# A change to a kernel

A Trainium2 kernel in Tile. Each change is traced through the code before it is run; then its result is given, and at the end why.

## The inputs

From the reference program:

~~~python
D_MODEL = 1024
BATCH = 1
SEQ = 256
DEPTH = 1
DEC_BATCH = 1
DEC_SEQ = 1024
PAST_LEN = 128
BRANCH_WIDTH = D_MODEL // 2
N_BRANCH = 4
SSD_HEAD_DIM = 64
SSD_HEADS = BRANCH_WIDTH // SSD_HEAD_DIM
SSD_GROUPS = 2
SSD_STATE = 64
SSD_CONV = 5
SSD_CHUNK = 128
SSD_CONV_CH = BRANCH_WIDTH + 2 * SSD_GROUPS * SSD_STATE
POOL_WINDOWS = (2, 4, 8, 16)
POOL_GROUPS = 4
POOL_GROUP_DIM = BRANCH_WIDTH // POOL_GROUPS
SGU_CHUNK = 128
SGU_GROUPS = 4
SGU_GROUP_DIM = BRANCH_WIDTH // SGU_GROUPS
GLA_HEADS = 4
GLA_KEY_DIM = 64
GLA_VAL_DIM = BRANCH_WIDTH // GLA_HEADS
GLA_GATE_RANK = 16
GLA_GATE_NORMALIZER = 16.0
GLA_CHUNK = 64
D_FF = 4 * D_MODEL
RMS_EPS = 1e-6
COL_SIZES = (BRANCH_WIDTH, SSD_CONV_CH, 2 * SSD_HEADS,
             BRANCH_WIDTH,
             BRANCH_WIDTH, BRANCH_WIDTH,
             GLA_HEADS * GLA_KEY_DIM, GLA_HEADS * GLA_KEY_DIM,
             BRANCH_WIDTH, BRANCH_WIDTH, 2 * GLA_GATE_RANK,
             N_BRANCH * D_MODEL)
~~~

## The kernel

This version passes the check below.

~~~python
from contextlib import ExitStack
import numpy as np
import concourse.bass as bass
import concourse.tile as tile
from concourse import mybir
from concourse._compat import with_exitstack
F32 = mybir.dt.float32
F32R = mybir.dt.float32r
U32 = mybir.dt.uint32
AF = mybir.ActivationFunctionType
ALU = mybir.AluOpType
AX = mybir.AxisListType
D = 1024
NTOK = 1280
NT = 10
CH = ((0, 256), (256, 512), (768, 512))
CT = ((0, 2), (2, 4), (6, 4))
SEQS = ((0, 2), (2, 10))
EPS = 1e-6
DFF = 4096
TCKW = dict()
EARLY = (0,)
ORDER = (0, 2, 1, 3)
GK_FILL = 4
SSD_FILL = (5, 5, 14)
GLA_FILL = (1.5, 16, 2, 4, 2, 7)
SGU_FILL = (15, 2, 4)
SMALL = {}
_off = 0
for _n, _w in (("conv_w", 30), ("conv_b", 6), ("dt_bias", 16), ("a_log", 16), ("ssd_d", 8),
               ("pool_scale", 4), ("gla_b", 4), ("gla_norm", 4)):
    SMALL[_n] = (_off, _w)
    _off += _w
NSMALL = _off
ROWS = {}
_off = 0
for _n, _w in (("mix_pre", 1024), ("mix_post", 1024), ("ffn_pre", 1024), ("ffn_post", 1024),
               ("ssd_norm", 512), ("sgu_norm", 512), ("sgu_b", 512)):
    ROWS[_n] = (_off, _w)
    _off += _w
NROWS = _off
Z_U = 0
XBC_U = Z_U + 8
MISC_U = XBC_U + 12
Q_U = MISC_U + 2
K_U = Q_U + 4
V_U = K_U + 4
R_U = V_U + 8
SV_U = R_U + 8
SU_U = SV_U + 8
PL_U = SU_U + 8
GATE_U = PL_U + 8
BR_U = GATE_U + 64
OUT_U = BR_U + 32
FF1_U = OUT_U + 16
FF2_U = FF1_U + 64
NUNITS = FF2_U + 64
@with_exitstack
def encoder_kernel(ctx, tc, x, wu, small, rows, w2, sguw, poolw, consts, y):
    nc = tc.nc
    PS = bass.MemoryType.PSUM
    PE, ACT, DVE, POOL, SP = nc.tensor, nc.scalar, nc.vector, nc.gpsimd, nc.sync
    def pool(name, bufs=1, **kw):
        return tc.alloc_tile_pool(name=name, bufs=bufs, reuse_waits="tile", **kw)
    dram = ctx.enter_context(tc.tile_pool(name="dram", bufs=1, space=bass.MemoryType.DRAM))
    cp = pool("const")
    hp = pool("h8")
    wp = pool("w")
    pmm = pool("pmm", space=PS)
    pmx = pool("pmx", space=PS)
    def mm_ps():
        return pmm.tile([128, 512], F32, tag="mm", name="mm", bufs=4)
    def mx_ps():
        return pmx.tile([128, 512], F32, tag="mx", name="mx", bufs=4)
    cst = cp.tile([128, 4, 128], F32, name="cst")
    SP.dma_start(out=cst, in_=consts)
    ident, maskf, maskb, ones = (cst[:, i, :] for i in range(4))
    sm = cp.tile([128, NSMALL], F32, name="sm")
    SP.dma_start(out=sm, in_=small)
    mh = cp.tile([128, 16], F32, name="mh")
    POOL.memset(mh, -0.5)
    def smv(name):
        o, w = SMALL[name]
        return sm[:, o:o + w]
    def row(name):
        o, w = ROWS[name]
        return rows[0, o:o + w].partition_broadcast(128)
    def rstd_of(p, ss, n, count, eps, name):
        ms = p.tile([128, n], F32, tag=name + "ms", name=name + "ms", bufs=2)
        DVE.tensor_scalar(out=ms, in0=ss, scalar1=1.0 / count, scalar2=eps, op0=ALU.mult, op1=ALU.add)
        rs = p.tile([128, n], F32, tag=name + "rs", name=name + "rs", bufs=2)
        POOL.tensor_tensor(out=rs, in0=ms, in1=mh[:, 0:n], op=ALU.pow)
        return rs
    def wload(u, hi=None, lo=None):
        raw = wp.tile([128, 512], F32, tag="raw", name="raw", bufs=3)
        SP.dma_start(out=raw, in_=wu[u])
        if hi is None:
            hi = wp.tile([128, 512], F32R, tag="w", name="whi", bufs=16)
            lo = wp.tile([128, 512], F32R, tag="w", name="wlo", bufs=16)
        ACT.copy(out=hi, in_=raw)
        DVE.tensor_tensor(out=lo, in0=raw, in1=hi.bitcast(F32), op=ALU.subtract)
        return hi, lo
    class WA:
        def __init__(self, u0, nk):
            self.nk = nk
            self.u = [wload(u0 + i) for i in range(nk // 4)]
        def get(self, p, k):
            return self.u[k // 4][p][:, (k % 4) * 128:(k % 4 + 1) * 128]
    class WB:
        def __init__(self, u0, nk, places=None):
            self.nk = nk
            self.u = [wload(u0 + i, *(places[i] if places else ())) for i in range(nk)]
        def get(self, p, k):
            return self.u[k][p]
    PASSES = ((0, 0), (0, 1), (1, 0))
    def gemm_a(ps, w, act, c, n):
        j, last = 0, 3 * w.nk - 1
        for k in range(w.nk):
            for a, b in PASSES:
                PE.matmul(ps[:, :n], w.get(a, k), act.rhs(b, k, c), start=j == 0, stop=j == last)
                j += 1
    def gemm_b(ps, w, act, t):
        j, last = 0, 3 * w.nk - 1
        for k in range(w.nk):
            for a, b in PASSES:
                PE.matmul(ps, act.lhs(b, k, t), w.get(a, k), start=j == 0, stop=j == last)
                j += 1
    class Acts:
        def __init__(self, name, cs=(0, 1, 2)):
            self.name = name
            self.t = [[None] * 5, [None] * 5]
            self.add(cs)
        def add(self, cs):
            for c in cs:
                for p in range(2):
                    for g in range(1 if c == 0 else 2):
                        self.t[p][2 * c - 1 + g if c else 0] = hp.tile(
                            [128, 4, 512] if c else [128, 8, 256], F32R, tag="h8", name=f"{self.name}{p}{c}{g}", bufs=10)
        def rhs(self, p, k, c):
            if c == 0:
                return self.t[p][0][:, k, :]
            return self.t[p][2 * c - 1 + k // 4][:, k % 4, :]
        def lhs(self, p, k, t):
            c = 0 if t < 2 else 1 if t < 6 else 2
            o = (t - CT[c][0]) * 128
            return self.rhs(p, k, c)[:, o:o + 128]
        def put(self, p, g, t):
            c = 0 if t < 2 else 1 if t < 6 else 2
            o = (t - CT[c][0]) * 128
            if c == 0:
                return self.t[p][0][:, 4 * g:4 * g + 4, o:o + 128]
            return self.t[p][2 * c - 1 + g][:, :, o:o + 128]
    def transpose_in(act, src, t):
        for g in range(2):
            tp = mx_ps()
            for i in range(4):
                k = 4 * g + i
                PE.transpose(tp[:, i * 128:(i + 1) * 128], src[:, k, :], ident)
            tp3 = tp.rearrange("p (a b) -> p a b", a=4)
            ACT.copy(out=act.put(0, g, t), in_=tp3)
            DVE.tensor_tensor(out=act.put(1, g, t), in0=tp3, in1=act.put(0, g, t).bitcast(F32), op=ALU.subtract)
    brd = [[dram.tile([4, 128, NTOK], F32, name=f"br{n}{p}") for p in "hl"] for n in range(4)]
    def put_tile(n, t, bh, bl):
        for p, b in enumerate((bh, bl)):
            SP.dma_start(out=brd[n][p][:, :, t * 128:t * 128 + 128].rearrange("k p t -> p k t"),
                         in_=b.bitcast(F32).rearrange("p (k t) -> p k t", k=4))
    ev = pool("ev", side="right")
    hT = Acts("hT")
    p0 = pool("p0")
    g0 = p0.tile([128, D], F32, name="g0")
    SP.dma_start(out=g0, in_=row("mix_pre"))
    for t in range(NT):
        xt = p0.tile([128, D], F32, name="xt", bufs=3)
        SP.dma_start(out=xt, in_=x[t * 128:(t + 1) * 128, :])
        xn = p0.tile([128, D], F32, name="xn", bufs=2)
        ss = p0.tile([128, 1], F32, name="ss", bufs=2)
        ACT.activation(out=xn, in_=xt, func=AF.Square, accum_out=ss)
        rs = rstd_of(p0, ss, 1, D, EPS, "n0")
        DVE.scalar_tensor_tensor(out=xn, in0=xt, scalar=rs, in1=g0, op0=ALU.mult, op1=ALU.mult)
        transpose_in(hT, xn.rearrange("p (k b) -> p k b", k=8), t)
    p0.release()
    def halves(ps, w, n, mm):
        j, last = 0, 3 * w.nk - 1
        for k in range(w.nk):
            for a, b in PASSES:
                mm(ps, w, a, b, k, j == 0, j == last)
                j += 1
            if k % 2:
                yield 6 * n / 2400.0
    def stream_a(w, evac):
        for c, (c0, n) in enumerate(CH):
            ps = mm_ps()
            yield from halves(ps, w, n, lambda ps, w, a, b, k, st, sp: PE.matmul(
                ps[:, :n], w.get(a, k), hT.rhs(b, k, c), start=st, stop=sp))
            evac(ps, c, c0, n)
    def stream_b(w, evac):
        for t in range(NT):
            ps = mm_ps()
            yield from halves(ps, w, 512, lambda ps, w, a, b, k, st, sp: PE.matmul(
                ps, hT.lhs(b, k, t), w.get(a, k), start=st, stop=sp))
            evac(ps, t)
    def scratch(name, n):
        return [dram.tile([128, 512], F32, name=f"{name}{i}") for i in range(n)]
    zd, svd = (scratch(nm, NT) for nm in ("zd", "svd"))
    vd, rd = (dram.tile([NT, 128, 512], F32, name=nm) for nm in ("vd", "rd"))
    qd, kd = ([dram.tile([128, NTOK], F32, name=f"{nm}{i}") for i in range(2)] for nm in "qk")
    sud, pld = (dram.tile([4, 128, NTOK], F32, name=nm) for nm in ("sud", "pld"))
    gtd = [[scratch(f"gtd{n}{d}", 3) for d in range(8)] for n in EARLY]
    def ev1(name):
        return ev.tile([128, 512], F32, tag="e1", name=name, bufs=3)
    def scaled(ps, n, mul):
        e = ev1("se")
        ACT.mul(out=e[:, :n], in_=ps[:, :n], mul=mul)
        return e
    def silu2(ps, n):
        th = ev1("th")
        ACT.activation(out=th[:, :n], in_=ps[:, :n], func=AF.Tanh, scale=0.5)
        DVE.scalar_tensor_tensor(out=th[:, :n], in0=th[:, :n], scalar=1.0, in1=ps[:, :n], op0=ALU.add, op1=ALU.mult)
        return th
    def gelu2(ps, n):
        a = ev1("ga")
        ACT.activation(out=a[:, :n], in_=ps[:, :n], func=AF.Square, scale=float(np.sqrt(0.044715)))
        DVE.scalar_tensor_tensor(out=a[:, :n], in0=a[:, :n], scalar=1.0, in1=ps[:, :n], op0=ALU.add, op1=ALU.mult)
        ACT.activation(out=a[:, :n], in_=a[:, :n], func=AF.Tanh, scale=float(np.sqrt(2.0 / np.pi)))
        DVE.scalar_tensor_tensor(out=a[:, :n], in0=a[:, :n], scalar=1.0, in1=ps[:, :n], op0=ALU.add, op1=ALU.mult)
        return a
    def tanh_half(ps, n):
        th = ev1("gt")
        ACT.activation(out=th[:, :n], in_=ps[:, :n], func=AF.Tanh, scale=0.5)
        return th
    tasks = []
    for dst, u0, mul in ((qd, Q_U, 0.125), (kd, K_U, 1.0)):
        for i in range(2):
            tasks.append((stream_a, WA, u0 + 2 * i, lambda ps, c, c0, n, d=dst[i], mul=mul: ACT.dma_start(
                out=d[:, c0:c0 + n], in_=scaled(ps, n, mul)[:, :n])))
    tasks.append((stream_b, WB, V_U, lambda ps, t: ACT.dma_start(out=vd[t], in_=scaled(ps, 512, 1.0))))
    tasks.append((stream_b, WB, R_U, lambda ps, t: SP.dma_start(out=rd[t], in_=silu2(ps, 512))))
    tasks.append((stream_b, WB, SV_U, lambda ps, t: SP.dma_start(out=svd[t], in_=gelu2(ps, 512))))
    for dsts, u0, f in ((sud, SU_U, gelu2), (pld, PL_U, lambda ps, n: scaled(ps, n, 1.0))):
        for g in range(4):
            tasks.append((stream_a, WA, u0 + 2 * g, lambda ps, c, c0, n, d=dsts[g], f=f: SP.dma_start(
                out=d[:, c0:c0 + n], in_=f(ps, n)[:, :n])))
    for i, n_b in enumerate(EARLY):
        for q in range(8):
            tasks.append((stream_a, WA, GATE_U + 16 * n_b + 2 * q, lambda ps, c, c0, n, d=gtd[i][q]: ACT.dma_start(
                out=d[c][:, :n], in_=tanh_half(ps, n)[:, :n])))
    def stream():
        w = tasks[0][1](tasks[0][2], 8)
        for i, (kind, load, u0, evac) in enumerate(tasks):
            nw = None
            for q, cost in enumerate(kind(w, evac)):
                if q == 3 and i + 1 < len(tasks):
                    nw = tasks[i + 1][1](tasks[i + 1][2], 8)
                yield cost
            w = nw
    pieces = stream()
    def fill(us):
        while us > 0:
            cost = next(pieces, None)
            if cost is None:
                return
            us -= cost
    w = WB(Z_U, 8)
    for t in range(NT):
        ps = mm_ps()
        gemm_b(ps, w, hT, t)
        SP.dma_start(out=zd[t], in_=silu2(ps, 512))
    order = ctx.enter_context(ExitStack())
    order.enter_context(tc.manual_schedule(engines={mybir.EngineType.PE}))
    sk = pool("sk")
    bc_cm = [sk.tile([128, NTOK + 4], F32, name=f"bccm{i}") for i in range(2)]
    b_tm = sk.tile([128, NT, 128], F32, name="b_tm")
    stb = sk.tile([128, NT, 256], F32, name="stb")
    cwh = sk.tile([128, 36], F32, name="cwh")
    ACT.mul(out=cwh, in_=sm[:, 0:36], mul=0.5)
    sv = pool("sv")
    def conv_gemm(i):
        w = WA(XBC_U + 2 * i, 8)
        pad = sv.tile([128, NTOK + 8], F32, name="pad", bufs=2)
        for a, b in ((0, 2), (258, 262), (1286, 1288)):
            POOL.memset(pad[:, a:b], 0.0)
        for c, (c0, n) in enumerate(CH):
            ps = mm_ps()
            gemm_a(ps, w, hT, c, n)
            o = 2 + c0 if c == 0 else 6 + c0
            ACT.copy(out=pad[:, o:o + n], in_=ps[:, :n])
        return pad
    w = WA(MISC_U, 8)
    misc = sv.tile([64, NTOK], F32, name="misc")
    for c, (c0, n) in enumerate(CH):
        ps = mm_ps()
        gemm_a(ps, w, hT, c, n)
        ACT.copy(out=misc[:, c0:c0 + n], in_=ps[0:64, :n])
    def s4(name):
        return sk.tile([128, 2, NT, 8], F32, name=name)
    def flat(a):
        return a.rearrange("p d t h -> p (d t h)")
    tp = mx_ps()
    for t in range(NT):
        PE.transpose(tp[:, t * 16:(t + 1) * 16], misc[32:48, t * 128:(t + 1) * 128], ident[32:48, 32:48])
    dtx, dt, dtt, dtu = s4("dtx"), s4("dt"), s4("dtt"), s4("dtu")
    for d in range(2):
        DVE.tensor_tensor(out=dtx[:, d], in0=tp[:, :160].rearrange("p (t e h) -> p e t h", t=NT, e=2)[:, d],
                          in1=smv("dt_bias")[:, 8 * d:8 * d + 8].unsqueeze(1).to_broadcast([128, NT, 8]), op=ALU.add)
    fx, fd, ft, fu = flat(dtx), flat(dt), flat(dtt), flat(dtu)
    ACT.activation(out=ft, in_=fx, func=AF.Abs)
    ACT.activation(out=ft, in_=ft, func=AF.Exp, scale=-1.0)
    DVE.tensor_scalar(out=fu, in0=ft, scalar1=1.0, scalar2=None, op0=ALU.add)
    ACT.activation(out=fd, in_=fu, func=AF.Ln)
    DVE.scalar_tensor_tensor(out=fd, in0=fx, scalar=0.0, in1=fd, op0=ALU.max, op1=ALU.add)
    DVE.scalar_tensor_tensor(out=ft, in0=fu, scalar=-1.0, in1=ft, op0=ALU.add, op1=ALU.subtract)
    DVE.reciprocal(out=fu, in_=fu)
    DVE.tensor_tensor(out=ft, in0=ft, in1=fu, op=ALU.mult)
    DVE.tensor_tensor(out=fd, in0=fd, in1=ft, op=ALU.subtract)
    ea = sk.tile([128, 16], F32, name="ea")
    ACT.activation(out=ea, in_=smv("a_log"), func=AF.Exp)
    for d in range(2):
        DVE.scalar_tensor_tensor(out=dtx[:, d], in0=dt[:, d], scalar=-1.0,
                                 in1=ea[:, 8 * d:8 * d + 8].unsqueeze(1).to_broadcast([128, NT, 8]),
                                 op0=ALU.mult, op1=ALU.mult)
    pad_b = conv_gemm(4)
    ps = mx_ps()
    PE.matmul(ps[:, 0:80], maskf, fx[:, 0:80], start=True, stop=True)
    PE.matmul(ps[:, 80:160], maskb, fx[:, 80:160], start=True, stop=True)
    PE.matmul(ps[:, 160:320], ones, fx, start=True, stop=True)
    acs, sdt, eacs = s4("acs"), dtt, dtu
    fa = flat(acs)
    ACT.copy(out=fa, in_=ps[:, 0:160])
    DVE.tensor_tensor(out=flat(sdt), in0=ps[:, 160:320], in1=fa, op=ALU.subtract)
    ACT.activation(out=flat(sdt), in_=flat(sdt), func=AF.Exp)
    DVE.tensor_tensor(out=flat(sdt), in0=flat(sdt), in1=fd, op=ALU.mult)
    ACT.activation(out=flat(eacs), in_=fa, func=AF.Exp)
    dec = sk.tile([128, 2, NT, 4], F32, name="dec")
    for g in range(2):
        ACT.activation(out=dec[64 * g:64 * g + 64].rearrange("p d t h -> p (d t) h"),
                       in_=ps[64 * g:64 * g + 64, 160:320].rearrange("p (q h) -> p q h", h=8)[:, :, 4 * g:4 * g + 4],
                       func=AF.Exp)
    acsd = [dram.tile([NT, 1024], F32, name=f"acsd{d}") for d in range(2)]
    pad_c = conv_gemm(5)
    for d in range(2):
        tp = mx_ps()
        PE.transpose(tp[0:80, 0:128], fa[:, 80 * d:80 * d + 80], ident)
        at = sk.tile([80, 128], F32, name="at", bufs=2)
        ACT.copy(out=at, in_=tp[0:80, 0:128])
        SP.dma_start(out=acsd[d].rearrange("t (h b) -> (t h) b", h=8), in_=at)
    def v8(a):
        return a.rearrange("p (h q) -> p h q", h=8)
    def bc8(a, n=64):
        return a.unsqueeze(2).to_broadcast([128, a.shape[1], n])
    def padt(t):
        return t * 128 if t < 2 else t * 128 + 4
    L = NTOK + 4
    xcm = [None] * 4
    for i in (4, 5, 0, 1, 2, 3):
        pad = pad_b if i == 4 else pad_c if i == 5 else conv_gemm(i)
        acc = bc_cm[i - 4] if i >= 4 else sv.tile([128, L], F32, name="xcm", bufs=4)
        DVE.tensor_scalar(out=acc, in0=pad[:, 0:L], scalar1=cwh[:, 5 * i:5 * i + 1], scalar2=cwh[:, 30 + i:31 + i],
                          op0=ALU.mult, op1=ALU.add)
        for k in range(1, 5):
            DVE.scalar_tensor_tensor(out=acc, in0=pad[:, k:k + L], scalar=cwh[:, 5 * i + k:5 * i + k + 1], in1=acc,
                                     op0=ALU.mult, op1=ALU.add)
        ACT.activation(out=pad[:, 0:L], in_=acc, func=AF.Tanh)
        DVE.scalar_tensor_tensor(out=acc, in0=pad[:, 0:L], scalar=1.0, in1=acc, op0=ALU.add, op1=ALU.mult)
        if i < 4:
            xcm[i] = acc
        elif i == 5:
            fill(4)
            for c, (t0, n) in enumerate(CT):
                tp = mx_ps()
                for q in range(n):
                    PE.transpose(tp[:, q * 128:(q + 1) * 128], bc_cm[0][:, padt(t0 + q):padt(t0 + q) + 128], ident)
                ACT.copy(out=b_tm[:, t0:t0 + n, :].rearrange("p a b -> p (a b)"), in_=tp[:, :n * 128])
    def chunk_state(ps, xs, d, t, p):
        sx = p.tile([128, 512], F32, name="sx", bufs=1)
        DVE.tensor_tensor(out=v8(sx), in0=v8(xs), in1=bc8(sdt[:, d, t, :]), op=ALU.mult)
        for g in range(2):
            PE.matmul(ps[64 * g:64 * g + 64, 0:256], b_tm[:, t, 64 * g:64 * g + 64], sx[:, 256 * g:256 * g + 256],
                      start=True, stop=True)
    def v2(a):
        return a.rearrange("p (g h) -> p g h", g=2)
    def v4(a):
        return a.rearrange("p (h q) -> p h q", h=4)
    xsd = scratch("xsd", NT)
    def token_major(t):
        tp = mx_ps()
        for i in range(4):
            PE.transpose(tp[:, i * 128:(i + 1) * 128], xcm[i][:, padt(t):padt(t) + 128], ident)
        xt = sv.tile([128, 512], F32, name="xst", bufs=2)
        ACT.copy(out=xt, in_=tp)
        ACT.dma_start(out=xsd[t], in_=xt)
        return xt
    def back_state(t, xt):
        if t not in (0, 2):
            ps = mx_ps()
            chunk_state(ps, xt, 1, t, sv)
            ACT.copy(out=stb[:, t], in_=ps[:, 0:256])
    fill(11)
    prev = None
    for t in list(range(NT - 1, -1, -1)):
        xt = token_major(t)
        fill(2)
        if prev:
            back_state(*prev)
        prev = t, xt
    back_state(*prev)
    for s0, s1 in SEQS:
        for a, b in zip(range(s1 - 1, s0 + 1, -1), range(s1 - 2, s0, -1)):
            tmp = sv.tile([128, 256], F32, name="rtmp", bufs=1)
            DVE.tensor_tensor(out=v4(tmp), in0=v4(stb[:, a]), in1=bc8(dec[:, 1, b, :]), op=ALU.mult)
            DVE.tensor_tensor(out=stb[:, b], in0=stb[:, b], in1=tmp, op=ALU.add)
    w2t = sv.tile([32, 512], F32, name="w2t")
    SP.dma_start(out=w2t, in_=w2)
    gkd = [dram.tile([128, NTOK], F32, name=f"gkd{h}") for h in range(4)]
    for hh in range(4):
        g1 = sv.tile([128, NTOK], F32, tag="pad", name="g1", bufs=2)
        g2 = sv.tile([128, NTOK], F32, tag="pad", name="g2", bufs=2)
        gb = smv("gla_b")[:, hh:hh + 1]
        for c, (c0, n) in enumerate(CH):
            ps = mx_ps()
            PE.matmul(ps[:, :n], w2t[:, 128 * hh:128 * hh + 128], misc[0:32, c0:c0 + n], start=True, stop=True)
            ACT.activation(out=g2[:, c0:c0 + n], in_=ps[:, :n], func=AF.Abs, bias=gb)
            DVE.tensor_scalar(out=g1[:, c0:c0 + n], in0=ps[:, :n], scalar1=gb, scalar2=0.0, op0=ALU.add, op1=ALU.min)
        fill(GK_FILL)
        ACT.activation(out=g2, in_=g2, func=AF.Exp, scale=-1.0)
        ACT.activation(out=g2, in_=g2, func=AF.Ln, bias=1.0)
        DVE.tensor_tensor(out=g1, in0=g1, in1=g2, op=ALU.subtract)
        SP.dma_start(out=gkd[hh], in_=g1)
    sv.release()
    sp = pool("sp")
    gnb = sp.tile([128, 512], F32, name="gnb")
    SP.dma_start(out=gnb, in_=row("ssd_norm"))
    ssd = {}
    rf = [None]
    def ssd_a(t):
        p0t = padt(t)
        xs = sp.tile([128, 512], F32, name="xs", bufs=2)
        SP.dma_start(out=xs, in_=xsd[t])
        E = []
        for d in range(2):
            e = sp.tile([128, 1024], F32, name="E", bufs=4)
            SP.dma_start(out=e, in_=acsd[d][t].partition_broadcast(128))
            E.append(e)
        zt = sp.tile([128, 512], F32, name="zt", bufs=2)
        SP.dma_start(out=zt, in_=zd[t])
        cb = sp.tile([128, 2, 128], F32, name="cb", bufs=2)
        for g in range(2):
            r = slice(64 * g, 64 * g + 64)
            ps = mx_ps()
            PE.matmul(ps[:, 0:128], bc_cm[0][r, p0t:p0t + 128], bc_cm[1][r, p0t:p0t + 128], start=True, stop=True)
            ACT.copy(out=cb[:, g, :], in_=ps[:, 0:128])
        for d in range(2):
            for h in range(8):
                eh = E[d][:, 128 * h:128 * h + 128]
                ACT.activation(out=eh, in_=eh, func=AF.Relu, scale=-1.0, bias=acs[:, d, t, h:h + 1])
            ACT.activation(out=E[d], in_=E[d], func=AF.Exp, scale=-1.0)
            DVE.tensor_tensor(out=v8(E[d]), in0=v8(E[d]), in1=bc8(dt[:, d, t, :], 128), op=ALU.mult)
        DVE.copy_predicated(out=v8(E[0]), mask=maskb.bitcast(U32).unsqueeze(1).to_broadcast([128, 8, 128]), data=v8(E[1]))
        e4 = E[0].rearrange("p (g h b) -> p g h b", g=2, h=4)
        DVE.tensor_tensor(out=e4, in0=e4, in1=cb.unsqueeze(2).to_broadcast([128, 2, 4, 128]), op=ALU.mult)
        DVE.tensor_tensor(out=cb, in0=cb, in1=ident.unsqueeze(1).to_broadcast([128, 2, 128]), op=ALU.mult)
        dg = sp.tile([128, 2], F32, name="dg", bufs=2)
        DVE.tensor_reduce(out=dg, in_=cb, op=ALU.add, axis=AX.X)
        co = sp.tile([128, 8], F32, name="co", bufs=2)
        DVE.tensor_tensor(out=v2(co), in0=v2(dt[:, 0, t, :]), in1=dg.unsqueeze(2).to_broadcast([128, 2, 4]), op=ALU.mult)
        DVE.tensor_tensor(out=co, in0=co, in1=smv("ssd_d"), op=ALU.add)
        yt = sp.tile([128, 512], F32, name="yt", bufs=2)
        DVE.tensor_tensor(out=v8(yt), in0=v8(xs), in1=bc8(co), op=ALU.mult)
        ssd[t] = E[0], xs, zt, yt
    def ssd_b(t):
        s0, s1 = SEQS[0] if t < 2 else SEQS[1]
        p0t = padt(t)
        E, xs, zt, yt = ssd[t]
        yd = mx_ps()
        for h in range(8):
            PE.matmul(yd[:, 64 * h:64 * h + 64], E[:, 128 * h:128 * h + 128], xs[:, 64 * h:64 * h + 64],
                      start=True, stop=True)
        y2 = sp.tile([128, 512], F32, name="y2", bufs=1)
        DVE.tensor_tensor(out=yt, in0=yd, in1=yt, op=ALU.add)
        dirs = [d for d in range(2) if s0 <= t + 2 * d - 1 < s1]
        d0, nd = dirs[0], len(dirs)
        for g in range(2):
            r = slice(64 * g, 64 * g + 64)
            cols = slice(256 * g, 256 * g + 256)
            yo = mx_ps()
            for d in dirs:
                PE.matmul(yo[:, 256 * d:256 * d + 256], bc_cm[1][r, p0t:p0t + 128], rf[0][r] if d == 0 else stb[r, t + 1],
                          start=True, stop=True)
            v = [a[:, 256 * d0:256 * (d0 + nd)].rearrange("p (d h q) -> p d h q", d=nd, h=4) for a in (y2, yo)]
            DVE.tensor_tensor(out=v[0], in0=v[1], op=ALU.mult,
                              in1=eacs[:, d0:d0 + nd, t, 4 * g:4 * g + 4].unsqueeze(3).to_broadcast([128, nd, 4, 64]))
            for d in dirs:
                DVE.tensor_tensor(out=yt[:, cols], in0=yt[:, cols], in1=y2[:, 256 * d:256 * d + 256], op=ALU.add)
        if t < s1 - 1:
            ps = mx_ps()
            chunk_state(ps, xs, 0, t, sp)
            nf = sp.tile([128, 256], F32, name="rf", bufs=2)
            if t == s0:
                ACT.copy(out=nf, in_=ps[:, 0:256])
            else:
                DVE.tensor_tensor(out=v4(nf), in0=v4(rf[0]), in1=bc8(dec[:, 0, t, :]), op=ALU.mult)
                DVE.tensor_tensor(out=nf, in0=nf, in1=ps[:, 0:256], op=ALU.add)
            rf[0] = nf
        DVE.tensor_tensor(out=yt, in0=yt, in1=zt, op=ALU.mult)
        ss = sp.tile([128, 2], F32, name="ssy", bufs=2)
        for g in range(2):
            ACT.activation(out=y2[:, 256 * g:256 * g + 256], in_=yt[:, 256 * g:256 * g + 256], func=AF.Square,
                           accum_out=ss[:, g:g + 1])
        rs = rstd_of(sp, ss, 2, 256, 4 * EPS, "ny")
        for g in range(2):
            DVE.scalar_tensor_tensor(out=yt[:, 256 * g:256 * g + 256], in0=yt[:, 256 * g:256 * g + 256],
                                     scalar=rs[:, g:g + 1], in1=gnb[:, 256 * g:256 * g + 256], op0=ALU.mult, op1=ALU.mult)
    def ssd_c(t):
        yt = ssd.pop(t)[-1]
        tp = mx_ps()
        for i in range(4):
            PE.transpose(tp[:, 128 * i:128 * i + 128], yt[:, 128 * i:128 * i + 128], ident)
        bh = ev.tile([128, 512], F32R, tag="bo", name="bh", bufs=3)
        bl = ev.tile([128, 512], F32R, tag="bo", name="bl", bufs=3)
        ACT.copy(out=bh, in_=tp)
        DVE.tensor_tensor(out=bl, in0=tp, in1=bh.bitcast(F32), op=ALU.subtract)
        put_tile(0, t, bh, bl)
    for t in range(NT + 2):
        if t < NT:
            ssd_a(t)
        fill(SSD_FILL[0] if t else SSD_FILL[2])
        if 1 <= t <= NT:
            ssd_b(t - 1)
        fill(SSD_FILL[1])
        if t >= 2:
            ssd_c(t - 2)
    sp.release()
    sk.release()
    gp = pool("gp")
    gnh = gp.tile([128, 4], F32, name="gnh")
    ACT.mul(out=gnh, in_=smv("gla_norm"), mul=0.5)
    reset = gp.tile([128, NT, 128], F32, name="reset")
    POOL.memset(reset, 1.0)
    POOL.memset(reset[0:64, :, 0:1], 0.0)
    POOL.memset(reset[64:128, :, 127:128], 0.0)
    rsf = reset.rearrange("p a b -> p (a b)")
    def bcl(a, n):
        return a.unsqueeze(2).to_broadcast([a.shape[0], a.shape[1], n])
    dbl = gp.tile([128, 128], F32, name="dbl")
    DVE.tensor_scalar(out=dbl, in0=ident, scalar1=1.0, scalar2=None, op0=ALU.add)
    gla = {}
    def gla_a(hh):
        qt = gp.tile([128, NT, 128], F32, name="qt", bufs=2)
        kt = gp.tile([128, NT, 128], F32, name="kt", bufs=2)
        g1 = gp.tile([128, NT, 128], F32, name="g1", bufs=1)
        g2 = gp.tile([128, NT, 128], F32, name="g2", bufs=1)
        f1, f2 = (a.rearrange("p a b -> p (a b)") for a in (g1, g2))
        SP.dma_start(out=f1, in_=gkd[hh])
        for dst, src in ((qt, qd), (kt, kd)):
            for b in range(2):
                SP.dma_start(out=dst[64 * b:64 * b + 64].rearrange("p a b -> p (a b)"),
                             in_=src[hh // 2][64 * (hh % 2):64 * (hh % 2) + 64, :])
        DVE.tensor_tensor_scan(out=f2[0:64], data0=rsf[0:64], data1=f1[0:64], initial=0.0, op0=ALU.mult, op1=ALU.add)
        DVE.tensor_tensor_scan(out=f2[64:128, ::-1], data0=rsf[64:128, ::-1], data1=f1[64:128, ::-1], initial=0.0,
                               op0=ALU.mult, op1=ALU.add)
        mid = gp.tile([128, NT], F32, name="mid", bufs=2)
        lst = gp.tile([128, NT], F32, name="lst", bufs=2)
        for b, (m, l) in enumerate(((63, 127), (64, 0))):
            r = slice(64 * b, 64 * b + 64)
            DVE.tensor_copy(out=mid[r], in_=g2[r, :, m])
            DVE.tensor_copy(out=lst[r], in_=g2[r, :, l])
        DVE.tensor_tensor(out=g2, in0=g2, in1=bcl(mid, 128), op=ALU.subtract)
        elm = gp.tile([128, NT], F32, name="elm", bufs=2)
        DVE.tensor_tensor(out=elm, in0=lst, in1=mid, op=ALU.subtract)
        for a in (mid, lst, elm):
            ACT.activation(out=a, in_=a, func=AF.Exp, scale=1.0 / 16)
        ACT.activation(out=f1, in_=f2, func=AF.Exp, scale=1.0 / 16)
        ACT.activation(out=f2, in_=f2, func=AF.Exp, scale=-1.0 / 16)
        DVE.tensor_tensor(out=qt, in0=qt, in1=g1, op=ALU.mult)
        DVE.tensor_tensor(out=kt, in0=kt, in1=g2, op=ALU.mult)
        return qt, kt, mid, lst, elm
    def gla_b(hh, nxt):
        qt, kt, mid, lst, elm = nxt
        vt = gp.tile([128, NT, 128], F32, name="vt", bufs=2)
        SP.dma_start(out=vt, in_=vd[:, :, 128 * hh:128 * hh + 128].rearrange("t p c -> p t c"))
        sa = gp.tile([128, NT, 128], F32, name="sa", bufs=1)
        ktms = []
        for c, (t0, n) in enumerate(CT):
            tp = mx_ps()
            for i in range(n):
                PE.transpose(tp[:, 128 * i:128 * i + 128], kt[:, t0 + i, :], ident)
            ktm = gp.tile([128, 512], F32, name="ktm", bufs=2)
            ACT.copy(out=ktm[:, :128 * n], in_=tp[:, :128 * n])
            ktms.append(ktm)
            if c:
                gla_state(c - 1, ktms, vt, sa, elm)
            fill(GLA_FILL[0])
        gla_state(2, ktms, vt, sa, elm)
        for s0, s1 in SEQS:
            for d in range(2):
                r = slice(64 * d, 64 * d + 64)
                order = list(range(s0, s1)) if d == 0 else list(range(s1 - 1, s0 - 1, -1))
                for a, b in zip(order[:-2], order[1:-1]):
                    DVE.scalar_tensor_tensor(out=sa[r, b, :], in0=sa[r, a, :], scalar=lst[r, b:b + 1], in1=sa[r, b, :],
                                             op0=ALU.mult, op1=ALU.add)
        ri = gp.tile([128, NT, 128], F32, name="ri", bufs=1)
        for s0, s1 in SEQS:
            POOL.memset(ri[0:64, s0, :], 0.0)
            POOL.memset(ri[64:128, s1 - 1, :], 0.0)
            DVE.tensor_tensor(out=ri[0:64, s0 + 1:s1, :], in0=sa[0:64, s0:s1 - 1, :], in1=bcl(mid[0:64, s0 + 1:s1], 128), op=ALU.mult)
            DVE.tensor_tensor(out=ri[64:128, s0:s1 - 1, :], in0=sa[64:128, s0 + 1:s1, :], in1=bcl(mid[64:128, s0:s1 - 1], 128),
                              op=ALU.mult)
        gla[hh] = qt, kt, vt, ri
    def gla_state(c, ktms, vt, sa, elm):
        t0, n = CT[c]
        ps = mx_ps()
        for i in range(n):
            PE.matmul(ps[:, 128 * i:128 * i + 128], ktms[c][:, 128 * i:128 * i + 128], vt[:, t0 + i, :], start=True, stop=True)
        DVE.tensor_tensor(out=sa[:, t0:t0 + n, :], in0=ps[:, :128 * n].rearrange("p (a b) -> p a b", a=n),
                          in1=bcl(elm[:, t0:t0 + n], 128), op=ALU.mult)
    def gla_att(hh, c):
        qt, kt = gla[hh][:2]
        t0, n = CT[c]
        m = 128 * n
        aps = []
        for d in range(2):
            ps = mx_ps()
            r = slice(64 * d, 64 * d + 64)
            for i in range(n):
                PE.matmul(ps[:, 128 * i:128 * i + 128], kt[r, t0 + i, :], qt[r, t0 + i, :], start=True, stop=True)
            aps.append(ps[:, :m].rearrange("p (a b) -> p a b", a=n))
        att = gp.tile([128, 4, 128], F32, name="att", bufs=2)[:, :n]
        ACT.copy(out=att, in_=aps[0])
        DVE.copy_predicated(out=att, mask=maskb.bitcast(U32).unsqueeze(1).to_broadcast([128, n, 128]), data=aps[1])
        DVE.tensor_tensor(out=att, in0=att, in1=dbl.unsqueeze(1).to_broadcast([128, n, 128]), op=ALU.mult)
        return att
    def gla_out(hh, c, att):
        qt, kt, vt, ri = gla[hh]
        t0, n = CT[c]
        rt = gp.tile([128, 4, 128], F32, name="rt", bufs=2)
        SP.dma_start(out=rt[:, :n], in_=rd[t0:t0 + n, :, 128 * hh:128 * hh + 128].rearrange("t p c -> p t c"))
        ps = mx_ps()
        for i in range(n):
            o = ps[:, 128 * i:128 * i + 128]
            PE.matmul(o, att[:, i, :], vt[:, t0 + i, :], start=True, stop=False)
            PE.matmul(o, qt[:, t0 + i, :], ri[:, t0 + i, :], start=False, stop=True)
        ss = gp.tile([128, 4], F32, name="sso", bufs=2)
        o1 = gp.tile([128, 4, 128], F32, name="o1", bufs=2)
        for i in range(n):
            ACT.activation(out=o1[:, i, :], in_=ps[:, 128 * i:128 * i + 128], func=AF.Square, accum_out=ss[:, i:i + 1])
        rs = rstd_of(gp, ss[:, :n], n, 128, EPS, f"no{n}")
        for i in range(n):
            DVE.scalar_tensor_tensor(out=o1[:, i, :], in0=ps[:, 128 * i:128 * i + 128], scalar=rs[:, i:i + 1],
                                     in1=rt[:, i, :], op0=ALU.mult, op1=ALU.mult)
        return o1
    def gla_store(hh, c, o1):
        t0, n = CT[c]
        m = 128 * n
        tp = mx_ps()
        for i in range(n):
            PE.transpose(tp[:, 128 * i:128 * i + 128], o1[:, i, :], ident)
        bh = ev.tile([128, 512], F32R, tag="bo", name="bh", bufs=3)
        bl = ev.tile([128, 512], F32R, tag="bo", name="bl", bufs=3)
        ACT.activation(out=bh[:, :m], in_=tp[:, :m], func=AF.Copy, scale=gnh[:, hh:hh + 1])
        DVE.scalar_tensor_tensor(out=bl[:, :m], in0=tp[:, :m], scalar=gnh[:, hh:hh + 1], in1=bh[:, :m].bitcast(F32),
                                 op0=ALU.mult, op1=ALU.subtract)
        for p, b in enumerate((bh, bl)):
            SP.dma_start(out=brd[3][p][hh, :, 128 * t0:128 * t0 + m], in_=b[:, :m].bitcast(F32))
    nxt = gla_a(0)
    fill(GLA_FILL[1])
    for hh in range(4):
        gla_b(hh, nxt)
        if hh < 3:
            nxt = gla_a(hh + 1)
        outs = []
        att = gla_att(hh, 0)
        fill(GLA_FILL[2] if hh else GLA_FILL[5])
        for c in range(3):
            a2 = gla_att(hh, c + 1) if c < 2 else None
            outs.append(gla_out(hh, c, att))
            att = a2
            fill(GLA_FILL[3])
            if c:
                gla_store(hh, c - 1, outs[c - 1])
        fill(GLA_FILL[4])
        gla_store(hh, 2, outs[2])
    gp.release()
    up = pool("up", side="right")
    wst = up.tile([128, 4, 128], F32, name="wst")
    SP.dma_start(out=wst, in_=sguw)
    snb = up.tile([128, 512], F32, name="snb")
    SP.dma_start(out=snb, in_=row("sgu_norm"))
    sbb = up.tile([128, 512], F32, name="sbb")
    SP.dma_start(out=sbb, in_=row("sgu_b"))
    pw = up.tile([128, 4, 128], F32, name="pw")
    SP.dma_start(out=pw, in_=poolw)
    PL = NTOK + 32
    def branch_out(n_b, k, c0, n, src, scale):
        bh = ev.tile([128, 512], F32R, tag="bo", name="bh", bufs=3)
        bl = ev.tile([128, 512], F32R, tag="bo", name="bl", bufs=3)
        ACT.activation(out=bh[:, :n], in_=src, func=AF.Copy, scale=scale)
        DVE.scalar_tensor_tensor(out=bl[:, :n], in0=src, scalar=scale, in1=bh[:, :n].bitcast(F32),
                                 op0=ALU.mult, op1=ALU.subtract)
        for p, b in enumerate((bh, bl)):
            SP.dma_start(out=brd[n_b][p][k, :, c0:c0 + n], in_=b[:, :n].bitcast(F32))
    def sgu_norm(t):
        a = up.tile([128, 512], F32, name="va", bufs=2)
        SP.dma_start(out=a, in_=svd[t])
        jk = up.tile([128, 512], F32, name="jk", bufs=3)
        ss = up.tile([128, 1], F32, name="ssv", bufs=2)
        ACT.activation(out=jk, in_=a, func=AF.Square, accum_out=ss)
        rs = rstd_of(up, ss, 1, 512, 4 * EPS, "nv")
        DVE.scalar_tensor_tensor(out=jk, in0=a, scalar=rs, in1=snb, op0=ALU.mult, op1=ALU.mult)
        return jk
    def sgu_mix(t, jk):
        ps = mx_ps()
        for g in range(4):
            PE.matmul(ps[:, 128 * g:128 * g + 128], jk[:, 128 * g:128 * g + 128], wst[:, g, :], start=True, stop=True)
        mt = up.tile([128, 512], F32, name="mt", bufs=2)
        DVE.tensor_tensor(out=mt, in0=ps, in1=sbb, op=ALU.add)
        a = up.tile([128, 512], F32, name="ua", bufs=2)
        SP.dma_start(out=a.rearrange("p (g b) -> p g b", g=4), in_=sud[:, :, 128 * t:128 * t + 128].rearrange("g p b -> p g b"))
        DVE.tensor_tensor(out=mt, in0=mt, in1=a, op=ALU.mult)
        bh = ev.tile([128, 512], F32R, tag="bo", name="bh", bufs=3)
        bl = ev.tile([128, 512], F32R, tag="bo", name="bl", bufs=3)
        ACT.activation(out=bh, in_=mt, func=AF.Copy, scale=0.5)
        DVE.scalar_tensor_tensor(out=bl, in0=mt, scalar=0.5, in1=bh.bitcast(F32), op0=ALU.mult, op1=ALU.subtract)
        put_tile(2, t, bh, bl)
    def pool_sums(g):
        win = 2 << g
        half = win // 2
        pad = up.tile([128, PL], F32, name="ppad", bufs=2)
        for a, b in ((0, 8), (264, 280), (1304, 1312)):
            POOL.memset(pad[:, a:b], 0.0)
        for o, c0, n in ((8, 0, 256), (280, 256, 1024)):
            SP.dma_start(out=pad[:, o:o + n], in_=pld[g][:, c0:c0 + n])
        s = up.tile([128, PL], F32, name="psum", bufs=2)
        src, ln, step = pad, PL, 1
        while step < win:
            ln -= step
            DVE.tensor_tensor(out=s[:, :ln], in0=src[:, :ln], in1=src[:, step:step + ln], op=ALU.add)
            src, step = s, 2 * step
        for a0, n in ((8, 256), (280, 1024)):
            for pos in list(range(half)) + list(range(n - half + 1, n)):
                cnt = min(pos + half - 1, n - 1) - max(pos - half, 0) + 1
                j = a0 + pos - half
                DVE.tensor_scalar(out=s[:, j:j + 1], in0=s[:, j:j + 1], scalar1=float(win) / cnt, scalar2=None, op0=ALU.mult)
            DVE.scalar_tensor_tensor(out=pad[:, a0:a0 + n], in0=s[:, a0 - half:a0 - half + n], scalar=1.0 / win,
                                     in1=pad[:, a0:a0 + n], op0=ALU.mult, op1=ALU.subtract)
        return pad
    def pool_mix(g, pad):
        for c, (c0, n) in enumerate(CH):
            o = 8 + c0 if c == 0 else 24 + c0
            ps = mx_ps()
            PE.matmul(ps[:, :n], pw[:, g, :], pad[:, o:o + n], start=True, stop=True)
            branch_out(1, g, c0, n, ps[:, :n], smv("pool_scale")[:, g:g + 1])
    pads = [pool_sums(0), None, None, None]
    jks = [sgu_norm(0), sgu_norm(1)]
    pads[1] = pool_sums(1)
    fill(SGU_FILL[0])
    for t in range(NT):
        if t + 2 < NT:
            jks.append(sgu_norm(t + 2))
        sgu_mix(t, jks[t])
        fill(SGU_FILL[1])
        if t in (1, 3, 5, 7):
            g = t // 2
            pool_mix(g, pads[g])
            if g < 2:
                pads[g + 2] = pool_sums(g + 2)
            fill(SGU_FILL[2])
    up.release()
    gt = pool("gt")
    def gate_tile(d, c, n):
        if d % 2:
            return gt.tile([128, n], F32, name=f"gth{n}", bufs=1 if c == 0 else 3)
        return wp.tile([128, 512], F32, tag="w", name="gth", bufs=16)
    spare = [gate_tile(1, c, n) for c, (c0, n) in enumerate(CH)]
    def gate(n_b, d):
        if n_b not in EARLY:
            w = WA(GATE_U + 16 * n_b + 2 * d, 8)
        ths = []
        for c, (c0, n) in enumerate(CH):
            th = spare.pop(0) if d % 2 and spare else gate_tile(d, c, n)
            if n_b in EARLY:
                SP.dma_start(out=th[:, :n], in_=gtd[EARLY.index(n_b)][d][c][:, :n])
            else:
                ps = mm_ps()
                gemm_a(ps, w, hT, c, n)
                ACT.activation(out=th[:, :n], in_=ps[:, :n], func=AF.Tanh, scale=0.5)
            ths.append(th)
        return ths
    for j, n_b in enumerate(ORDER):
        br = [[gt.tile([128, NTOK], F32R, name=f"bt{p}{k}") for k in range(4)] for p in range(2)]
        for k in range(4):
            for p in range(2):
                SP.dma_start(out=br[p][k].bitcast(F32), in_=brd[n_b][p][k])
        if j == 0:
            fill(1e9)
            order.close()
            ev.release()
            mp = pool("mp", side="right")
            merged = mp.tile([128, 8, NTOK], F32, name="merged")
        nxt = gate(n_b, 0)
        class BrAct:
            def rhs(self, p, k, c):
                return br[p][k][:, CH[c][0]:CH[c][0] + CH[c][1]]
        for d in range(8):
            ths = nxt
            wb = WA(BR_U + 8 * n_b + d, 4)
            if d < 7:
                nxt = gate(n_b, d + 1)
            for c, (c0, n) in enumerate(CH):
                ps = mm_ps()
                gemm_a(ps, wb, BrAct(), c, n)
                dst = merged[:, d, c0:c0 + n]
                th = ths[c][:, :n]
                if j == 0:
                    DVE.scalar_tensor_tensor(out=dst, in0=th, scalar=1.0, in1=ps[:, :n], op0=ALU.add, op1=ALU.mult)
                else:
                    DVE.scalar_tensor_tensor(out=th, in0=th, scalar=1.0, in1=ps[:, :n], op0=ALU.add, op1=ALU.mult)
                    DVE.tensor_tensor(out=dst, in0=dst, in1=th, op=ALU.add)
    gt.release()
    q0 = pool("q0")
    op = pool("op")
    wt = [hp.tile([128, 4, 512], F32R, tag="h8", name=f"wout{i}", bufs=10) for i in range(4)]
    h2T = Acts("h2T", (0, 1))
    x2d = [dram.tile([128, D], F32, name=f"x2d{t}") for t in range(NT)]
    gpost = op.tile([128, D], F32, name="gpost")
    SP.dma_start(out=gpost, in_=row("mix_post"))
    gpre = op.tile([128, D], F32, name="gpre")
    SP.dma_start(out=gpre, in_=row("ffn_pre"))
    order = ctx.enter_context(ExitStack())
    order.enter_context(tc.manual_schedule(engines={mybir.EngineType.PE}))
    def split(t):
        sh = op.tile([128, 8, 128], F32R, name="sh", bufs=2)
        sl = op.tile([128, 8, 128], F32R, name="sl", bufs=2)
        m = merged[:, :, 128 * t:128 * t + 128]
        ACT.mul(out=sh, in_=m, mul=0.5)
        DVE.scalar_tensor_tensor(out=sl, in0=m, scalar=0.5, in1=sh.bitcast(F32), op0=ALU.mult, op1=ALU.subtract)
        class SpAct:
            def lhs(self, p, k, t):
                return (sh, sl)[p][:, k, :]
        return SpAct()
    def k4(a):
        return a.rearrange("p (k b) -> p k b", b=128)
    def residual(t, ps):
        xt = op.tile([128, D], F32, name="oxt", bufs=2)
        SP.dma_start(out=xt, in_=x[t * 128:(t + 1) * 128, :])
        ht = merged[:, :, 128 * t:128 * t + 128]
        ss = op.tile([128, 3], F32, name="oss", bufs=2)
        for i in range(2):
            hh = ht[:, 4 * i:4 * i + 4, :]
            ACT.activation(out=hh, in_=k4(ps[i]), func=AF.Square, accum_out=ss[:, i:i + 1])
            DVE.tensor_tensor(out=hh, in0=k4(ps[i]), in1=k4(gpost[:, 512 * i:512 * i + 512]), op=ALU.mult)
        DVE.tensor_tensor(out=ss[:, 2:3], in0=ss[:, 0:1], in1=ss[:, 1:2], op=ALU.add)
        rs = rstd_of(op, ss[:, 2:3], 1, D, EPS, "op")
        DVE.scalar_tensor_tensor(out=k4(xt), in0=ht, scalar=rs, in1=k4(xt), op0=ALU.mult, op1=ALU.add)
        SP.dma_start(out=x2d[t], in_=xt)
        s2 = op.tile([128, 1], F32, name="os2", bufs=2)
        ACT.activation(out=ht, in_=k4(xt), func=AF.Square, accum_out=s2)
        rs = rstd_of(op, s2, 1, D, EPS, "oq")
        DVE.scalar_tensor_tensor(out=ht, in0=k4(xt), scalar=rs, in1=k4(gpre), op0=ALU.mult, op1=ALU.mult)
        return ht
    w = [WB(OUT_U, 8), WB(OUT_U + 8, 8, [(wt[k // 4][:, k % 4, :], wt[2 + k // 4][:, k % 4, :]) for k in range(8)])]
    act = split(0)
    pend = []
    for t in range(NT):
        nact = split(t + 1) if t + 1 < NT else None
        ps = [mm_ps(), mm_ps()]
        for half in range(2):
            gemm_b(ps[half], w[half], act, t)
        act = nact
        pend.append(residual(t, ps))
        if 1 <= t <= CT[2][0]:
            transpose_in(h2T, pend[t - 1], t - 1)
    hid, fin = {}, {}
    h2T.add((2,))
    def ffn1(f):
        w = WA(FF1_U + 2 * f, 8)
        hq, nb = (qp, 2) if f % 3 else (q0, 1)
        hh = hq.tile([128, NTOK], F32R, name="hidh", bufs=nb)
        hl = hq.tile([128, NTOK], F32R, name="hidl", bufs=nb)
        for c, (c0, n) in enumerate(CH):
            if f == 0:
                for t in ((6, 7), (8,), (9,))[c]:
                    transpose_in(h2T, pend[t], t)
            ps = mm_ps()
            gemm_a(ps, w, h2T, c, n)
            r = q0.tile([128, 512], F32, name="relu", bufs=2)
            ACT.activation(out=r[:, :n], in_=ps[:, :n], func=AF.Relu)
            ACT.activation(out=r[:, :n], in_=r[:, :n], func=AF.Square)
            ACT.copy(out=hh[:, c0:c0 + n], in_=r[:, :n])
            DVE.tensor_tensor(out=hl[:, c0:c0 + n], in0=r[:, :n], in1=hh[:, c0:c0 + n].bitcast(F32), op=ALU.subtract)
        hid[f] = (hh, hl)
    ffn1(0)
    order.close()
    op.release()
    mp.release()
    qp = pool("qp", side="right")
    fp = pool("fp")
    acc = [fp.tile([128, D], F32, name=f"acc{t}") for t in range(NT)]
    gfin = fp.tile([128, D], F32, name="gfin")
    SP.dma_start(out=gfin, in_=row("ffn_post"))
    def ffn2(fs, first, last):
        ws = [[wload(FF2_U + 2 * f + e) for e in range(2)] for f in fs]
        for t in range(NT):
            for e in range(2):
                ps = mm_ps()
                j, end = 0, 3 * len(fs) - 1
                for i, f in enumerate(fs):
                    for a, p in PASSES:
                        PE.matmul(ps, hid[f][p][:, 128 * t:128 * t + 128], ws[i][e][a], start=j == 0, stop=j == end)
                        j += 1
                dst = acc[t][:, 512 * e:512 * e + 512]
                if first:
                    ACT.copy(out=dst, in_=ps)
                else:
                    DVE.tensor_tensor(out=dst, in0=dst, in1=ps, op=ALU.add)
                if last:
                    if e == 0:
                        xt = fp.tile([128, D], F32, name="fx", bufs=2)
                        SP.dma_start(out=xt, in_=x2d[t])
                        fin[t] = xt, fp.tile([128, 2], F32, name="fss", bufs=2)
                    ACT.activation(out=mx_ps(), in_=dst, func=AF.Square, accum_out=fin[t][1][:, e:e + 1])
            if last and t:
                finish(t - 1)
        if last:
            finish(NT - 1)
    def finish(t):
        xt = fin[t][0]
        ss = fin[t][1]
        s1 = fp.tile([128, 1], F32, name="fs1", bufs=2)
        DVE.tensor_tensor(out=s1, in0=ss[:, 0:1], in1=ss[:, 1:2], op=ALU.add)
        rs = rstd_of(fp, s1, 1, D, EPS, "fn")
        for e in range(2):
            cols = slice(512 * e, 512 * e + 512)
            a = acc[t][:, cols]
            DVE.tensor_tensor(out=a, in0=a, in1=gfin[:, cols], op=ALU.mult)
        for e in range(2):
            cols = slice(512 * e, 512 * e + 512)
            a = acc[t][:, cols]
            DVE.scalar_tensor_tensor(out=a, in0=a, scalar=rs, in1=xt[:, cols], op0=ALU.mult, op1=ALU.add)
            SP.dma_start(out=y[t * 128:(t + 1) * 128, cols], in_=a)
    NF = DFF // 128
    blocks = [(0,)] + [(f, f + 1) for f in range(1, NF - 3, 2)] + [(NF - 3, NF - 2, NF - 1)]
    nxt = 1
    for b, fs in enumerate(blocks):
        while nxt < min(NF, fs[0] + 3):
            ffn1(nxt)
            nxt += 1
        ffn2(fs, b == 0, b == len(blocks) - 1)
    fp.release()
    qp.release()
    q0.release()
    for p in (pmx, pmm, wp, hp, cp):
        p.release()
def _unit_a(w, cols):
    k = w.shape[0] // 512
    return w[:, cols].reshape(k, 4, 128, 128).transpose(0, 2, 1, 3).reshape(k, 128, 512)
def _unit_b(w, c0):
    return w[:, c0:c0 + 512].reshape(-1, 128, 512)
def _layout(inp):
    w_in = inp["w_in"][0]
    u = []
    def a(w, c0, n):
        for i in range(n):
            u.append(_unit_a(w, slice(c0 + 128 * i, c0 + 128 * i + 128)))
    u.append(_unit_b(w_in, 0))
    a(w_in, 512, 6)
    u.append(_unit_a(w_in, np.r_[4368:4400, 1280:1296, 1280:1360]))
    a(w_in, 2832, 2)
    a(w_in, 3088, 2)
    u.append(_unit_b(w_in, 3344))
    u.append(_unit_b(w_in, 3856))
    u.append(_unit_b(w_in, 2320))
    a(w_in, 1808, 4)
    a(w_in, 1296, 4)
    a(w_in, 4400, 32)
    for n in range(4):
        a(inp["w_branch"][0, n], 0, 8)
    for e in range(2):
        u.append(_unit_b(inp["w_out"][0], 512 * e))
    a(inp["w_ff1"][0], 0, 32)
    ff2 = inp["w_ff2"][0].reshape(32, 128, 2, 512).transpose(0, 2, 1, 3).reshape(64, 128, 512)
    u.append(ff2)
    wu = np.concatenate(u, 0)
    assert wu.shape[0] == NUNITS, wu.shape
    def cols(v):
        return v.reshape(-1, 128).T
    def bc(v):
        return np.broadcast_to(v.reshape(1, -1), (128, v.size))
    gb = inp["gla_gate_b"][0].reshape(2, 4, 64)
    small = np.concatenate([
        inp["ssd_conv_w"][0].reshape(5, 6, 128).transpose(2, 1, 0).reshape(128, 30),
        cols(inp["ssd_conv_b"][0]),
        bc(inp["ssd_dt_bias"][0]), bc(inp["ssd_a_log"][0]), bc(inp["ssd_d"][0]),
        cols(inp["pool_scale"][0]),
        gb.transpose(0, 2, 1).reshape(128, 4),
        cols(inp["gla_norm"][0]),
    ], 1)
    rows = np.concatenate([inp[k][0].reshape(-1) for k in (
        "norm_mix_pre", "norm_mix_post", "norm_ffn_pre", "norm_ffn_post", "ssd_norm", "sgu_norm", "sgu_b")])[None]
    g2 = inp["gla_gate_w2"][0].reshape(2, 16, 4, 64)
    w2 = np.zeros((2, 16, 4, 2, 64), g2.dtype)
    for d in range(2):
        w2[d, :, :, d, :] = g2[d]
    i = np.arange(128)
    consts = np.stack([np.eye(128), i[:, None] <= i[None], i[:, None] >= i[None], np.ones((128, 128))], 1).astype(np.float32)
    return {
        "x": np.concatenate([inp["x_prompt"][0], inp["x_sample"][0]], 0),
        "wu": wu,
        "small": small,
        "rows": rows,
        "w2": w2.reshape(32, 512),
        "sguw": inp["sgu_w"][0].transpose(2, 0, 1),
        "poolw": inp["pool_w"][0].transpose(1, 0, 2),
        "consts": consts,
    }
def kernel(**inputs):
    import concourse.bacc as _bacc
    from concourse.bass_utils import run_bass_kernel_spmd as _run
    nc = _bacc.Bacc("TRN2", target_bir_lowering=False, num_devices=1)
    arrays, args = {}, []
    for name, a in _layout({k: np.asarray(v) for k, v in inputs.items()}).items():
        a = np.ascontiguousarray(a)
        arrays[f"in_{name}_dram"] = a
        args.append(nc.dram_tensor(f"in_{name}_dram", a.shape, mybir.dt.from_np(a.dtype), kind="ExternalInput").ap())
    args.append(nc.dram_tensor("out_0_dram", (NTOK, D), F32, kind="ExternalOutput").ap())
    with tile.TileContext(nc, **TCKW) as tc:
        encoder_kernel(tc, *args)
    r = _run(nc, [arrays], core_ids=[0])
    got = r.results[0]["out_0_dram"]
    return got[None, :256], got[None, 256:]
~~~

## The check

Each version is built for the chip and then run in the instruction-level simulator with its race detector on. The run must end, and the outputs must be finite and agree with the reference within bounds. A version can fail by a data race, a semaphore race, a deadlock, NaN or inf, wrong values, a read of memory that it has not written, or a refusal by the build. The simulator fills memory that was never written with NaN and refuses most reads of bytes that still belong to an earlier tile. Tile gives a tile its slot at its first write; tiles of one tag take their slots in the order in which the code first writes them, while other ready work may be reordered; a deadlock over slots is found when the kernel is built.

## Change 1, to the kernel above

~~~diff
--- before.py
+++ after.py
@@ -229,17 +229,21 @@
         ACT.activation(out=th[:, :n], in_=ps[:, :n], func=AF.Tanh, scale=0.5)
         return th
     tasks = []
-    for dst, u0, mul in ((qd, Q_U, 0.125), (kd, K_U, 1.0)):
-        for i in range(2):
-            tasks.append((stream_a, WA, u0 + 2 * i, lambda ps, c, c0, n, d=dst[i], mul=mul: ACT.dma_start(
-                out=d[:, c0:c0 + n], in_=scaled(ps, n, mul)[:, :n])))
+    def project(u0, dst, mul):
+        tasks.append((stream_a, WA, u0, lambda ps, c, c0, n: ACT.dma_start(
+            out=dst[:, c0:c0 + n], in_=scaled(ps, n, mul)[:, :n])))
+    for i in range(2):
+        project(Q_U + 2 * i, qd[i], 0.125)
+    tasks.append((stream_b, WB, R_U, lambda ps, t: SP.dma_start(out=rd[t], in_=silu2(ps, 512))))
+    for i in range(2):
+        project(K_U + 2 * i, kd[i], 1.0)
     tasks.append((stream_b, WB, V_U, lambda ps, t: ACT.dma_start(out=vd[t], in_=scaled(ps, 512, 1.0))))
-    tasks.append((stream_b, WB, R_U, lambda ps, t: SP.dma_start(out=rd[t], in_=silu2(ps, 512))))
+    for g in range(4):
+        project(PL_U + 2 * g, pld[g], 1.0)
     tasks.append((stream_b, WB, SV_U, lambda ps, t: SP.dma_start(out=svd[t], in_=gelu2(ps, 512))))
-    for dsts, u0, f in ((sud, SU_U, gelu2), (pld, PL_U, lambda ps, n: scaled(ps, n, 1.0))):
-        for g in range(4):
-            tasks.append((stream_a, WA, u0 + 2 * g, lambda ps, c, c0, n, d=dsts[g], f=f: SP.dma_start(
-                out=d[:, c0:c0 + n], in_=f(ps, n)[:, :n])))
+    for g in range(4):
+        tasks.append((stream_a, WA, SU_U + 2 * g, lambda ps, c, c0, n, d=sud[g]: SP.dma_start(
+            out=d[:, c0:c0 + n], in_=gelu2(ps, n)[:, :n])))
     for i, n_b in enumerate(EARLY):
         for q in range(8):
             tasks.append((stream_a, WA, GATE_U + 16 * n_b + 2 * q, lambda ps, c, c0, n, d=gtd[i][q]: ACT.dma_start(
~~~

### Trace

1. The diff, in order.
   - Hunk, first part: the q/k loop is replaced by a helper `project(u0, dst, mul)` that appends one `stream_a` task, whose evacuation goes through `scaled` and `ACT.dma_start`. It touches tag `e1`, `qd`, `kd` and `pld`.
   - The R task (`rd`, `silu2`, SP) moves from after V to between Q and K.
   - V follows K. The four `pld` tasks move ahead of SV, and their stores move from SP to ACT.
   - SV comes next, then the four `sud` tasks (still SP, `gelu2`). The gate tasks stay last.
   - The list is now q0 q1 r k0 k1 v pl0-3 sv su0-3 gate0-7. No shape, pool, `bufs` or fill constant changes. PE order changes through the generator, as does the rotation of tags `w`, `raw`, `mm` and `e1`.

2. Closures. Does any lambda capture a loop variable late? In `project` the lambda uses `dst` and `mul`, which are parameters of that call, so each task has its own. `su` binds `d=sud[g]` as a default. `evac(ps, c, c0, n)` matches both lambdas' four positional parameters. Units: `Q_U + 2 * i`, `K_U + 2 * i`, `PL_U + 2 * g` and `SU_U + 2 * g` are the old ones; R and V keep theirs. Scales stay 0.125 for q and 1.0 for k and pl. Destinations and weights stay paired. Closed.

3. Cost of the tasks. `halves` yields on odd k, so 4 pieces per PSUM tile, each of `6 * n / 2400.0`: 0.64 for n=256 and 1.28 for n=512. A `stream_a` task is 4·0.64 + 8·1.28 = 12.8; a `stream_b` task is 10·4·1.28 = 51.2. Cumulative ends: q 25.6, r 76.8, k 102.4, v 153.6, pl 204.8, sv 256.0, su 307.2, gate 409.6. The evacuation after a tile's fourth piece runs only on the next resume, so a consumer needs one piece past the boundary.

4. Question: is any scratch tensor read in program order before its task has been traced? Such a read would find unwritten DRAM, since no dependency could be recorded. All costs are multiples of 0.64, so `fill(x)` consumes at least x rounded up to that grid.
   - Before `gla_a(0)`: `fill(4)` ≥4.48; `fill(11)` ≥11.52; ten `fill(2)` ≥25.6; four `fill(GK_FILL)` ≥17.92.
   - SSD loop, t=0: 14 gives ≥14.08, and 5 gives ≥5.12. t=1..11: 22 fills of 5 give ≥112.64.
   - Sum ≥191.36.

5. GLA consumers. `gla_a(0)` loads `qd` and `kd`; k ends at 102.4, far below 191.36. `gla_b(0)` loads `vd`, complete at 153.6. `gla_out` loads `rd`, complete at 76.8. K and V are later than before, yet still at least 37.7 ahead of their first reader. Closed by `fill(SSD_FILL[0] if t else SSD_FILL[2])` running for twelve trips before `sp.release()`.

6. SGU and pool consumers. GLA fills: `fill(16)` ≥16. Per head, three of 1.5 give ≥5.76, three of 4 give ≥13.44 and the final 2 gives 2.56. The middle one gives ≥7.04 for head 0 and 2.56 for the others. Head 0 is ≥28.8 and the other three ≥24.32 each, 72.96. Total at `gp.release()` is ≥309.12.
   - `pool_sums(0)` reads `pld[0]`: pl ended at 204.8.
   - `sgu_norm(0)` reads `svd[0]`: sv ended at 256.
   - `sgu_mix(0)` reads `sud[:, :, 0:128]`, all four g; su ends at 307.2. This is the tight one. Before it stands `fill(SGU_FILL[0])` with 15, ≥15.36, so ≥324.48. That is beyond 307.2 plus one resume, so the last evacuation of su3 has been traced.
   - The bound takes the smallest overshoot everywhere. With mostly 1.28 pieces the real figure is higher.

7. Gate consumer. `gtd` is read by `gate(0, d)` after `fill(1e9)`, which drains the generator including its last `evac`. `gate` is first called after that. Closed.

8. Slots of tag `w` (16). WA with nk=8 takes 2 units, 4 tiles; WB takes 16. The prefetch runs at `q == 3`. New transitions are q1→r, r→k0, k1→v, v→pl0, pl3→sv, sv→su0, su3→gate0: only a→b, b→a and a→a.
   - a→b: q1 holds 4 and r wants 16, so r's last four tiles wait until q1's matmuls end. Those matmuls precede r's in PE order and need nothing of r.
   - b→a: k0's tiles wait for r's tile t=9. None of r's matmuls need k0.
   - The old b→b handovers, the heaviest demand, are gone. No cycle arises.

9. Does another user of `w` fall between the r prefetch and r's end? `fill(4)` takes pieces 0.64·4 + 1.28·2 = 5.12 of q0, and its q==3 loads q1. Then `conv_gemm(0..3)` take 4 tiles each. `fill(11)` takes q0's remaining 7.68, then four of q1 at 0.64 and one at 1.28: 11.52. The r load is therefore traced at q1's q==3, after the last conv load. Nothing else takes `w` or `raw` until the gate phase. The conv weights ahead of r are released by conv matmuls already earlier in PE order. Closed.

10. PSUM and `e1`. `mm_ps()` is followed at once by six matmuls before the first yield, so tiles are first written in code order. At most one generator tile is open, as `halves` fills one at a time. Evacuation needs ACT or DVE and one `e1` tile, freed by its own store; later PE work is not among its needs. While weight copies wait for a slot, Tile may place other ready ACT and DVE work, so evacuations are not tied behind them.

11. `pld` stores from ACT. The source is an SBUF `e1` tile in F32, the destination a DRAM tile in F32: no cast and no transpose, legal for an ACT-issued DMA (the Trainium skill's DMA page puts plain copies on SP or ACT). That page also warns that neither the same queue nor the same engine orders two DMAs. The reader `SP.dma_start(out=pad[:, o:o + n], in_=pld[g][:, c0:c0 + n])` is ordered through Tile's tracking of the DRAM tile, which waits for completion across queues. The ACT mul before the store likewise gets a semaphore. No race found.

12. Numerics and space. Each projection keeps its PASSES order, weights and activation `hT`, so values do not change. `hT` lives until the gates, past all tasks. No tile was added, so no space question arises.

13. Weighing. No fault survived. The riskiest new access is `sgu_mix(0)` reading `sud`, now last before the gates; it closes with `fill(SGU_FILL[0])`, at least 324.48 against 307.2. `gla_a(0)` reading `kd` has 191.36 against 102.4. The forecast is a pass.

Verdict before the run: it passes the check (chance of passing: 95 in 100).

### Result

The version passed the check.

## Why change 1 passed

A near version deadlocked:

~~~text
DeadlockException: Deadlock detected!
Tile whi_1172 (needed by I-1174, InstTensorCopy from kernel.py::100) is waiting for a slot of tag 'w' of pool 'w' (bufs=16); all of that tag's slots are held by whi_1099, whi_1105, whi_1111, whi_1117, whi_1123, whi_1129, whi_1135, whi_1141, wlo_1100, wlo_1106, wlo_1112, wlo_1118, wlo_1124, wlo_1130, wlo_1136, wlo_1142.
Tile raw_1204 (needed by I-1205, InstDMACopy from kernel.py::96) is waiting for a slot of tag 'raw' (without tag= or offset=, a tile's tag is its name) of pool 'w' (bufs=3); all of that tag's slots are held by raw_1170, raw_1176, raw_1198.
[cut]
~~~

From that version to this one:

~~~diff
--- before.py
+++ after.py
@@ -229,13 +229,16 @@
         ACT.activation(out=th[:, :n], in_=ps[:, :n], func=AF.Tanh, scale=0.5)
         return th
-    tasks = [(stream_b, WB, R_U, lambda ps, t: SP.dma_start(out=rd[t], in_=silu2(ps, 512)))]
-    for dst, u0, mul in ((qd, Q_U, 0.125), (kd, K_U, 1.0)):
-        for i in range(2):
-            tasks.append((stream_a, WA, u0 + 2 * i, lambda ps, c, c0, n, d=dst[i], mul=mul: ACT.dma_start(
-                out=d[:, c0:c0 + n], in_=scaled(ps, n, mul)[:, :n])))
+    tasks = []
+    def project(u0, dst, mul):
+        tasks.append((stream_a, WA, u0, lambda ps, c, c0, n: ACT.dma_start(
+            out=dst[:, c0:c0 + n], in_=scaled(ps, n, mul)[:, :n])))
+    for i in range(2):
+        project(Q_U + 2 * i, qd[i], 0.125)
+    tasks.append((stream_b, WB, R_U, lambda ps, t: SP.dma_start(out=rd[t], in_=silu2(ps, 512))))
+    for i in range(2):
+        project(K_U + 2 * i, kd[i], 1.0)
     tasks.append((stream_b, WB, V_U, lambda ps, t: ACT.dma_start(out=vd[t], in_=scaled(ps, 512, 1.0))))
     for g in range(4):
-        tasks.append((stream_a, WA, PL_U + 2 * g, lambda ps, c, c0, n, d=pld[g]: ACT.dma_start(
-            out=d[:, c0:c0 + n], in_=scaled(ps, n, 1.0)[:, :n])))
+        project(PL_U + 2 * g, pld[g], 1.0)
     tasks.append((stream_b, WB, SV_U, lambda ps, t: SP.dma_start(out=svd[t], in_=gelu2(ps, 512))))
     for g in range(4):
~~~

The riskiest place is the first task. `pieces` loads `tasks[0]` only when `fill(4)` first resumes it, just before `conv_gemm(0)` to `conv_gemm(3)`. PE order there is manual.

Here `tasks[0]` comes from `project(Q_U + 2 * i, qd[i], 0.125)`: WA with two units, four `w` tiles. `fill(4)` yields four pieces of 0.64 and two of 1.28, 5.12 in all. The fourth piece prefetches q1, so eight of 16 slots are held. Two conv loads fit in the rest, and each later one takes slots freed by conv matmuls earlier in PE order. R's 16 tiles are asked for only inside `fill(11)`, after the conv loop.

The near version put `stream_b, WB, R_U` first. Its `fill(4)` loads eight hi and eight lo tiles, matching the eight `whi` and eight `wlo` holders in the message, and runs four of R's 40 pieces. The rest of R stands after the conv matmuls in PE order, while those wait for slots R holds. By the numbering, the waiting `whi_1172` is q0's prefetch, asked for at R's fourth piece (`q == 3`): between `wlo_1142` and `raw_1170` fit the last unit's two copies, one PSUM tile and the 24 matmuls of four pieces. `conv_gemm(0)`'s weights are asked for after it, its staging tiles being `raw_1198` and the waiting `raw_1204`. The message shows the full tag; the manual order comes from the code.

On a chip. No chip run of this version is shown, and a pass in the simulator leaves that open.

The trace in hindsight. The forecast was right. Step 9 decided it: it places R's load at q1's `q == 3`, inside `fill(11)`, after the last conv load. Its 7.68 and 11.52 recount correctly, though it leaves out the slot count during the convs: eight held, eight free.

Step 8 is false in "New transitions are q1→r, r→k0, k1→v": k1→v and sv→su0 already stood in the old order, so five of the seven are new.

The sums of steps 3 to 6 recount: 191.36, 309.12 and 324.48 against 102.4, 256 and 307.2. The pass settles the doubts over unwritten `sud` and `kd` and over slots, for this schedule.

To carry over. When tasks of a lazily started weight stream are reordered under a manual PE order, count the slots that the first task and its prefetch hold at the first `fill`, and check that the foreground loads before the next `fill` fit in the remainder or in slots freed by earlier PE work.
